# A change to a kernel

A Trainium2 kernel in raw Bass. Each change is traced through the code before it is run; then its result is given, and at the end why.

## The inputs

From the reference program:

~~~python
D_MODEL = 1024
BATCH = 1
SEQ = 512
DEPTH = 1
DEC_BATCH = 1
DEC_SEQ = 32
PAST_LEN = 128
CHUNK = 64
QBLOCK = 128
EPS = 1e-6
NEG_INF = -1e30
A_HEADS = 8
A_HEAD_DIM = 64
A_WIDTH = A_HEADS * A_HEAD_DIM
DECAY_LORA = 64
AAA_LORA = 64
GATE_LORA = 160
A_COLS = 3 * A_WIDTH + DECAY_LORA + AAA_LORA + GATE_LORA
GN_EPS = 64e-5
SPLIT_A = (A_WIDTH, 2 * A_WIDTH, 3 * A_WIDTH, 3 * A_WIDTH + DECAY_LORA,
           3 * A_WIDTH + DECAY_LORA + AAA_LORA)
B_HEADS = 4
B_HEAD_DIM = 64
B_VDIM = 2 * B_HEAD_DIM
B_QK_WIDTH = B_HEADS * 2 * B_HEAD_DIM
B_V_WIDTH = B_HEADS * B_VDIM
B_COLS = 2 * B_QK_WIDTH + B_V_WIDTH
GATE_COLS = 2 * D_MODEL
N_IN = A_COLS + B_COLS + GATE_COLS
SPLIT_IN = (A_COLS, A_COLS + B_QK_WIDTH, A_COLS + 2 * B_QK_WIDTH, A_COLS + B_COLS)
D_FF = ((8 * D_MODEL + 3 * 256 - 1) // (3 * 256)) * 256
kernel_name = 'rwkv7_diffattn_gated_streaming_encoder'
~~~

The reference program's inputs, by name, type and shape:

~~~text
x_prompt: float32 [1, 512, 1024]
x_sample: float32 [1, 32, 1024]
cache_k: float32 [1, 1, 128, 4, 2, 64]
cache_v: float32 [1, 1, 128, 4, 128]
state_wkv: float32 [1, 1, 8, 64, 64]
state_shift: float32 [1, 1, 1, 1824]
norm_mix_pre: float32 [1, 1024]
norm_mix_post: float32 [1, 1024]
norm_ffn_pre: float32 [1, 1024]
norm_ffn_post: float32 [1, 1024]
w_in: float32 [1, 1024, 5408]
b_gate: float32 [1, 2048]
rwkv_mu: float32 [1, 1824]
rwkv_w0: float32 [1, 512]
rwkv_w2: float32 [1, 64, 512]
rwkv_a0: float32 [1, 512]
rwkv_a2: float32 [1, 64, 512]
rwkv_g2: float32 [1, 160, 512]
rwkv_k_k: float32 [1, 512]
rwkv_k_a: float32 [1, 512]
rwkv_r_k: float32 [1, 8, 64]
rwkv_ln_w: float32 [1, 512]
rwkv_ln_b: float32 [1, 512]
diff_lq1: float32 [1, 64]
diff_lk1: float32 [1, 64]
diff_lq2: float32 [1, 64]
diff_lk2: float32 [1, 64]
diff_subln: float32 [1, 128]
w_out_a: float32 [1, 512, 1024]
w_out_b: float32 [1, 512, 1024]
w_o: float32 [1, 1024, 1024]
w_ffn_in: float32 [1, 1024, 5632]
w_ffn_out: float32 [1, 2816, 1024]
~~~

## The kernel

This version passes the check below. Parts that the changes do not touch are left out, as marked.

~~~python
import math
from contextlib import ExitStack
import numpy as np
import concourse.bass as bass
from concourse import mybir
ALU = mybir.AluOpType
ACT = mybir.ActivationFunctionType
AX = mybir.AxisListType
F32 = mybir.dt.float32
F32R = mybir.dt.float32r
P = 128
D = 1024
KT = D // P
SEQ, DEC, PAST = 512, 32, 128
TOK = SEQ + DEC
HALF = TOK // 2
J = TOK + 1
JS = SEQ + 1
CHUNK = 64
NCH = SEQ // CHUNK
EPS = 1e-6
NEG = -1e30
AH, AD = 8, 64
AW = AH * AD
CT = AW // P
GATE_LORA = 160
A_COLS = 3 * AW + 64 + 64 + GATE_LORA
GN_EPS = 64e-5
BH, BD_, BV = 4, 64, 128
BW = BH * BV
N_IN = A_COLS + 3 * BW + 2 * D
D_FF = ((8 * D + 3 * 256 - 1) // (3 * 256)) * 256
FT = D_FF // P
LAM_INIT = 0.8 - 0.6 * math.exp(0.0)
SCALE = BD_ ** -0.5
DECAY = math.exp(-0.5)
LEVELS = [2, 4, 8, 16, 32]
TILES = [(t * P, P) for t in range(SEQ // P)] + [(SEQ, DEC)]
NT = len(TILES)
SAMPLE = NT - 1
NC = 15
CCOL = [min(P * i, A_COLS - P) for i in range(NC)]
CR, CK, CV, CWA, CG, CG2 = 0, 4, 8, 12, 13, 14
G2P = P - 32
PV_SHIFT, PV_MU, PV_W0, PV_A0, PV_KK, PV_KA, PV_RK, PV_LNW, PV_LNB, PV_BG = 0, 15, 30, 34, 38, 42, 46, 50, 54, 58
PV_N = PV_BG + 2 * KT
K_ID, K_SC = 0, P
K_M0 = K_SC + 2 * P
K_LV = K_M0 + P
K_BD = K_LV + len(LEVELS) * 64
K_I64 = K_BD + P
K_SCAN = K_I64 + 64
K_N = K_SCAN + J
# ... lines 54 to 71 left out
DENSE = [("qkv", i) for i in range(12)] + [("c", i) for i in range(NC)]
# ... lines 73 to 76 left out
BLOCK = {d: n for n, d in enumerate(DENSE)}
DOWN_PARTS = [(0, 8), (8, 7), (15, 7)]
UNITS, SEGS = [], []
# ... lines 80 to 91 left out
UNIT_END = {u: max(n for n, s in enumerate(SEGS) if s[0] == u) + 1 for u in range(len(UNITS))}
BLOCK_END = {d: max(n for n, s in enumerate(SEGS) if s[1:] == d) + 1 for d in DENSE}
UNIT_OF = {}
# ... lines 95 to 99 left out
WKV = [(t, g) for t in range(NT) for g in range(2)]
def levels(t):
    return range(len(LEVELS) if t < SAMPLE else len(LEVELS) - 1)
def schedule():
    def dense(kind, i, part=0, parts=1):
        return ("dense", kind, i, part, parts)
    def skew(n, *stages):
        return [(st, i - k) for i in range(n + len(stages) - 1) for k, st in enumerate(stages) if 0 <= i - k < n]
# ... lines 108 to 127 left out
    for st in skew(NT, "oA", "ofin"):
# ... lines 129 to 144 left out
    def filler(n):
        out, fill[:n] = fill[:n], []
        return out
    for t in range(NT):
        s += [("init",)] if t == SAMPLE else []
        for st in ("tok", "sb", "sk"):
            s += [("w", st, t, g) for g in range(2)]
        s += filler(1)
        for st in ("x0", "gv"):
            s += [("w", st, t, g) for g in range(2)]
        for lv in levels(t):
            for st in ("wm", "wd", "wt"):
                s += [(st, lv, t, g) for g in range(2)]
        s += filler(1)
        for st in ("wu", "ef", "chain0", "q", "ya"):
            s += [("w", st, t, g) for g in range(2)]
        s += filler(2 if t == 0 else 1)
        for st in ("yb",) + (("chain1",) if t < SAMPLE else ()):
# ... lines 163 to 166 left out
    s += [("ymean", c) for c in range(CT)] + [("yvar", c) for c in range(CT)] + [("yfin", c) for c in range(CT)]
    s += [dense("outA", i) for i in range(8)]
    for r, kind in enumerate(("wo", "down")):
        for i in range(8):
            s += [dense(kind, i)] + ([("ztok", r, i - 1)] if i else [])
        s += [("ztok", r, 7)]
        s += skew(NT, "zA0", "zB", "zC") + [("ffn",)] if r == 0 else [("zA1", t) for t in range(NT)]
    return s
SCHEDULE = schedule()
def fills(step):
# ... lines 177 to 209 left out
    if k in ("ymean", "yvar"):
        return ["m0", "m1"]
    if k == "yfin":
        return ["g0", "g1"]
# ... lines 214 to 216 left out
FILL = {}
# ... lines 218 to 220 left out
def encoder_kernel(nc, i_, o_):
# ... lines 222 to 224 left out
    def sb(name, shape, dt=F32, at=ctx):
        return at.enter_context(nc.sbuf_tensor(name, shape, dt))
    def sem(name):
        return ctx.enter_context(nc.semaphore(name))
# ... lines 229 to 231 left out
    gain = sb("gain", [P, D])
    pv = sb("pv", [P, PV_N])
    pvh = sb("pvh", [P, PV_N])
    ident = sb("ident", [P, P])
    ssq = sb("ssq", [P, NT])
    rms = sb("rms", [P, NT])
    rstd = sb("rstd", [P, NT])
    cst = sb("cst", [P, K_N], at=phase2)
# ... lines 240 to 242 left out
    g2a = sb("g2a", [P, AW], at=phase2)
    g2b = sb("g2b", [P, AW], at=phase2)
# ... lines 245 to 247 left out
    C = sb("C", [P, NC, J + 1], at=phase2)
    dtmp = sb("dtmp", [P, J], at=phase2)
    mb = sb("mb", [P, 8, TOK], at=phase2)
# ... lines 251 to 255 left out
    X = sb("X", [P, 2, 4, P], at=phase2)
    XT = sb("XT", [P, 2, 4, P], at=phase2)
# ... lines 258 to 285 left out
    AR = sb("AR", [P, CT, 2, J], at=region)
    bonus = sb("bonus", [P, CT, J], at=region)
    ga = sb("ga", [P, 8, TOK], at=region)
    inner = ExitStack()
# ... lines 290 to 301 left out
    y_hi = sb("y_hi", [P, CT, TOK], F32R, at=inner)
    y_lo = sb("y_lo", [P, CT, TOK], F32R, at=inner)
    mixt = sb("mixt", [P, TOK], at=inner)
# ... lines 305 to 307 left out
    S = sb("S", [P, FT, 2, TOK], F32R)
    x1 = sb("x1", [P, NT, D])
# ... lines 310 to 313 left out
    h2_lo = sb("h2_lo", [P, KT, TOK], F32R)
    ftmp = z[:, :, :].rearrange("p t n -> p (t n)")
    f_t, f_s = ftmp[:, 0:TOK], ftmp[:, TOK:2 * TOK]
    dps = [ctx.enter_context(nc.psum_tensor(f"dense{i}", [P, 2, 512], F32)) for i in range(2)]
    side = [ctx.enter_context(nc.psum_tensor(f"side{i}", [P, 512], F32)) for i in range(4)]
# ... lines 319 to 326 left out
    stored = sem("stored")
    kout_stored = [sem(f"kout_stored{i}") for i in range(2)]
    names = """ident_loaded x_sq x_normed x_hi cst_loaded small_loaded att_loaded gain_loaded lam_prod lam_exp
        params_done smax sattn o_rms o_scaled o_hi_done last_done shifted lora_a kinv shift_set rw_w rw_kk ksq ksqrt
        rw_g rw_p rw_gm rw_e2 rw_bo rw_done zeroed init_loaded xt_init x_upd st_bd
        y_sq y_hi_done y_done mixed mix_hi mix_done gain_used x1_loaded gain2_loaded zrms zres xrms xnorm z_hi
        f_tanh f_hi f_lo"""
    s_ = {n: sem(n) for n in names.split()}
    x_sems = [sem(f"x_loaded{t}") for t in range(NT)]
    def bank(step, f):
        return side[FILL[(step, f)] % 4]
    def open_bank(pe, step, f):
        n = FILL[(step, f)]
        if n >= 4:
            pe.wait_ge(drained[n % 4], n // 4)
        return side[n % 4]
    def full_bank(eng, step, f):
        n = FILL[(step, f)]
        eng.wait_ge(filled, n + 1)
        return side[n % 4]
    def drain_sem(step, f):
        return drained[FILL[(step, f)] % 4]
    def landed(eng, step, f):
        n = FILL[(step, f)]
        eng.wait_ge(drained[n % 4], n // 4 + 1)
    def block_full(eng, d):
        eng.wait_ge(seg_done, BLOCK_END[d])
        return dps[BLOCK[d] % 2]
    def block_sem(d):
        return dense_read[BLOCK[d] % 2]
    def block_landed(eng, d):
        eng.wait_ge(dense_read[BLOCK[d] % 2], BLOCK[d] // 2 + 1)
    class Chain:
        def __init__(self, eng, s):
            self.eng, self.s, self.count = eng, s, {}
        def __call__(self, ins):
            self.mark(ins, self.s, "")
        def mark(self, ins, s, name):
            self.count[name] = self.count.get(name, 0) + 1
            ins.then_inc(s, 1)
            self.eng.wait_ge(s, self.count[name])
    def x_rows(t):
        return i_["x_prompt"][0, t * P:(t + 1) * P, :] if t < SAMPLE else i_["x_sample"][0, :, :]
    def y_rows(t):
        return o_["y_prompt"][0, t * P:(t + 1) * P, :] if t < SAMPLE else o_["y_sample"][0, :, :]
    w_in = i_["w_in"][0].rearrange("(k p) n -> p k n", p=P)
# ... lines 373 to 379 left out
    def st_count(t, ch, g):
        return 4 * t + 2 * ch + g + 1
    def key_tiles(t):
        return [(kt * P, P) for kt in range(t + 1)] if t < SAMPLE else [(0, PAST), (PAST, DEC)]
    def chunks(t):
        return [(c, CHUNK) for c in range(2)] if t < SAMPLE else [(0, DEC)]
    def first(t):
        return TILES[t][0] if t < SAMPLE else JS
    N_SMALL, N_ATT = 16, 7
    @block.sync
    def _(sp):
        def rows(ap2, r0, n):
            sp.dma_start(pv_rows[r0:r0 + n, :], ap2).then_inc(s_["small_loaded"], 16)
        def load_parameters():
            sp.dma_start(cst[:, :], i_["cst"][:, :]).then_inc(s_["cst_loaded"], 16)
            for ap1, r0 in ((i_["state_shift"][0, 0, 0], PV_SHIFT), (i_["rwkv_mu"][0], PV_MU)):
                rows(ap1[0:14 * P].rearrange("(r c) -> r c", c=P), r0, 14)
# ... lines 397 to 402 left out
            sp.dma_start(wa2[64:P, :], i_["rwkv_a2"][0]).then_inc(s_["small_loaded"], 16)
            sp.dma_start(g2a[:, :], i_["rwkv_g2"][0, 0:P, :]).then_inc(s_["small_loaded"], 16)
            sp.dma_start(g2b[G2P:P, :], i_["rwkv_g2"][0, P:GATE_LORA, :]).then_inc(s_["small_loaded"], 16)
            sp.dma_start(ck_in[:, :], i_["cache_k"][0, 0].rearrange("t h n d -> t (h n d)")).then_inc(s_["att_loaded"], 16)
            sp.dma_start(cv[:, :], i_["cache_v"][0, 0].rearrange("t h e -> t (h e)")).then_inc(s_["att_loaded"], 16)
# ... lines 408 to 446 left out
        def split(slot):
            nc.gpsimd.tensor_scalar(w_hi[:, slot, :], w_raw[:, slot, :], 1.0, 0.0, ALU.mult, ALU.add).then_inc(hi_split, 1)
        def split_lo(slot):
            nc.gpsimd.tensor_tensor(w_lo[:, slot, :], w_raw[:, slot, :], w_hi[:, slot, :].bitcast(F32),
                                    ALU.subtract).then_inc(w_split, 1)
        def unit(u):
            pool.wait_ge(raw_loaded[u % 2], 16 * (u // 2 + 1))
            if u >= 2:
                pool.wait_ge(seg_done, UNIT_END[u - 2])
            split(u % 2)
            pool.wait_ge(hi_split, u + 1)
            split_lo(u % 2)
# ... lines 459 to 471 left out
    def ffn_mm(pe, three, b, u):
        for n in range(KT):
            ins = three(dps[b % 2], w_hi[:, u % 2, n * P:(n + 1) * P], w_lo[:, u % 2, n * P:(n + 1) * P],
                        h2_hi[:, n, :], h2_lo[:, n, :], n == 0, n == KT - 1)
        ins.then_inc(seg_done, 1)
    def wkv_pe(pe, step, transposes, close):
        t, g = step[2], step[3]
        n, j0 = TILES[t][1], first(t)
        heads = [(c, p) for c in range(2) for p in range(2)]
        if step[0] in ("wm", "wd", "wt"):
# ... lines 482 to 508 left out
        st = step[1]
# ... lines 510 to 516 left out
        elif st in ("sb", "sk"):
# ... lines 518 to 558 left out
        elif st in ("chain0", "chain1"):
# ... lines 560 to 600 left out
    def _(pe):
        count = [0]
        def close(ins, step, f):
            assert FILL[(step, f)] == count[0], (step, f)
            count[0] += 1
            ins.then_inc(filled, 1)
        def three(acc, whi, wlo, rhi, rlo, first, final):
            for n, (w, r) in enumerate(((whi, rhi), (whi, rlo), (wlo, rhi))):
                for hf in range(2):
                    ins = pe.matmul(acc[:, hf, 0:HALF], w, r[:, hf * HALF:(hf + 1) * HALF],
                                    start=first and n == 0, stop=final and n == 2)
            return ins
        def dense(kind, i, part, nparts):
            d = (kind, i)
            b = BLOCK[d]
            if kind in ("qkv", "c") and b == 0:
                landed(pe, ("normB", SAMPLE), "n1")
            if kind == "outB":
                landed(pe, ("ofin", SAMPLE), "o")
            if kind == "outA":
                pe.wait_ge(s_["y_done"], 2 * CT)
            if kind == "wo":
                pe.wait_ge(s_["mix_done"], 8)
            if kind == "down":
                pe.wait_ge(s_["f_lo"], FT)
            if b >= 2 and part == 0:
                pe.wait_ge(dense_read[b % 2], b // 2)
            acc = dps[b % 2]
            parts = UNIT_OF[d]
            for p, (u, seg) in enumerate(parts):
                pe.wait_ge(w_split, u + 1)
                if kind in ("outA", "outB"):
                    hi, lo = (y_hi, y_lo) if kind == "outA" else (o_hi, o_lo)
                    ops = [(k * 256 + (i % 2) * P, hi[:, k, :], lo[:, k, :]) for k in range(CT)]
                elif kind == "wo":
                    ops = [(k * P, S[:, k, 0, :], S[:, k, 1, :]) for k in range(KT)]
                elif kind == "down":
                    k0, kn = DOWN_PARTS[p]
                    ops = [(k * P, S[:, k0 + k, 0, :], S[:, k0 + k, 1, :]) for k in range(kn)]
                else:
                    ops = [(k * P, h_hi[:, k, :], h_lo[:, k, :]) for k in range(KT)]
                here = range(len(ops) * part // nparts, len(ops) * (part + 1) // nparts)
                for n in here:
                    c, rh, rl = ops[n]
                    ins = three(acc, w_hi[:, u % 2, c:c + P], w_lo[:, u % 2, c:c + P], rh, rl,
                                p == 0 and n == 0, p == len(parts) - 1 and n == len(ops) - 1)
                if part == nparts - 1:
                    ins.then_inc(seg_done, 1)
        def transposes(step, f, pieces):
            b = open_bank(pe, step, f)
            for c0, src in pieces:
                n, m = src.shape[0], src.shape[1]
                ins = pe.transpose(b[0:m, c0:c0 + n], src, ident[0:n, 0:n])
            close(ins, step, f)
        pe.wait_ge(s_["ident_loaded"], 16)
        for step in SCHEDULE:
# ... lines 657 to 758 left out
            elif k in ("ymean", "yvar"):
                c = step[1]
                if k == "ymean":
                    landed(pe, ("w", "yb", SAMPLE, c // 2), "y")
                    src = AR[:, c, 1, :]
                else:
                    pe.wait_ge(s_["y_sq"], c + 1)
                    src = AR[:, c, 0, :]
                for i, (a, b_) in enumerate(((0, HALF), (HALF, J))):
                    b = open_bank(pe, step, f"m{i}")
                    close(pe.matmul(b[:, 0:b_ - a], cst[:, K_BD:K_BD + P], src[:, a:b_], start=True, stop=True),
                          step, f"m{i}")
            elif k == "yfin":
                c = step[1]
                for i, (a, b_) in enumerate(((0, HALF), (HALF, J))):
                    b = open_bank(pe, step, f"g{i}")
                    pe.matmul(b[:, 0:b_ - a], g2a[:, c * P:(c + 1) * P], C[:, CG, 1 + a:1 + b_], start=True, stop=False)
                    close(pe.matmul(b[:, 0:b_ - a], g2b[G2P:P, c * P:(c + 1) * P], C[G2P:P, CG2, 1 + a:1 + b_],
                                    start=False, stop=True), step, f"g{i}")
# ... lines 778 to 782 left out
            elif k == "zC":
                t, n = step[1], TILES[step[1]][1]
                pe.wait_ge(s_["xnorm"], t + 1)
                for i in range(2):
                    transposes(step, f"n{i}", [(kk * n, z[0:n, t, (4 * i + kk) * P:(4 * i + kk + 1) * P])
# ... lines 788 to 803 left out
    def _(act):
        A = Chain(act, ach)
        n_stored = [0]
        f_act = nc.scalar.activation
        def store(dst, src):
            act.dma_start(dst, src).then_inc(stored, 16)
            n_stored[0] += 1
        def drain(ins, step, f):
            ins.then_inc(drain_sem(step, f), 1)
        def halves(hi, step, f, t0, n, name, k0):
            b = full_bank(act, step, f)
            f_act(hi[:, k0:k0 + 4, t0:t0 + n], b[:, 0:4 * n].rearrange("p (k n) -> p k n", k=4), ACT.Copy).then_inc(
                s_[name], 1)
        act.dma_start(ident[:, :], i_["cst"][:, K_ID:K_ID + P]).then_inc(s_["ident_loaded"], 16)
        for step in SCHEDULE:
            k = step[0]
# ... lines 820 to 901 left out
            elif k == "ksquare":
                c = step[1]
                act.wait_ge(s_["shifted"], NC)
                if c == 0:
                    landed(act, ("ofin", SAMPLE), "o")
                    act.wait_ge(stored, 16 * n_stored[0])
                    for m in range(2):
                        act.wait_ge(kout_stored[m], 16 * (3 - m))
                A.mark(f_act(AR[:, c, 0, :], C[:, CK + c, 1:1 + J], ACT.Square, scale=pv[:, PV_KK + c:PV_KK + c + 1]),
                       s_["ksq"], "ksq")
            elif k == "krsqrt":
                act.wait_ge(s_["kinv"], CT)
                for c in range(CT):
                    A.mark(f_act(AR[:, c, 0, :], AR[:, c, 0, :], ACT.Sqrt), s_["ksqrt"], "ksqrt")
# ... lines 916 to 941 left out
            elif k == "init0":
                act.wait_ge(s_["zeroed"], 1)
                src = i_["state_wkv"][0, 0].rearrange("(c p) v k -> p v c k", p=2)
                for p in range(2):
                    act.dma_start(sio[64 * p:64 * p + 64, :, 64 * p:64 * p + 64], src[p]).then_inc(s_["init_loaded"], 16)
            elif k == "w":
                _, st, t, g = step
# ... lines 949 to 974 left out
            elif k == "final":
                _, t, g = step
                b = full_bank(act, step, "f")
                act.wait_ge(stored, 16 * n_stored[0])
                bv = b[:, 0:2 * P].rearrange("p (c k) -> p c k", c=2)
                A(f_act(sout[0:64, :, :], bv[0:64, :, 0:64], ACT.Copy))
# ... lines 981 to 984 left out
            elif k == "yvar":
                c = step[1]
                for i, (a, b_) in enumerate(((0, HALF), (HALF, J))):
                    b = full_bank(act, step, f"m{i}")
                    drain(f_act(AR[:, c, 0, a:b_], b[:, 0:b_ - a], ACT.Sqrt, scale=1.0 / AD, bias=GN_EPS), step, f"m{i}")
            elif k == "yfin":
                c = step[1]
                landed(act, step, "g1")
                if c == 0:
                    act.wait_ge(stored, 16 * n_stored[0])
                A.mark(f_act(y_hi[:, c, 0:SEQ], AR[:, c, 1, 0:SEQ], ACT.Copy), s_["y_hi_done"], "y_hi_done")
                A.mark(f_act(y_hi[:, c, SEQ:TOK], AR[:, c, 1, JS:J], ACT.Copy), s_["y_hi_done"], "y_hi_done")
            elif k in ("zA0", "zA1"):
                r, t = int(k[-1]), step[1]
                n = TILES[t][1]
                landed(act, ("ztok", r, 7), "z0")
                landed(act, ("ztok", r, 7), "z1")
                A(f_act(dps[0][0:n, :, :], z[0:n, t, :].rearrange("p (a b) -> p a b", a=2), ACT.Square,
                        accum_out=ssq[0:n, t:t + 1]))
                A.mark(f_act(rms[0:n, t:t + 1], ssq[0:n, t:t + 1], ACT.Sqrt, scale=1.0 / D, bias=EPS), s_["zrms"], "zrms")
                if r:
                    for u in [t - 1] * (t > 0) + [t] * (t == SAMPLE):
                        act.wait_ge(s_["zres"], NT + u + 1)
                        store(y_rows(u), z[0:TILES[u][1], u, :])
            elif k == "zB":
                t = step[1]
                n = TILES[t][1]
                act.wait_ge(s_["zres"], t + 1)
                A(f_act(dps[0][0:n, :, :], x1[0:n, t, :].rearrange("p (a b) -> p a b", a=2), ACT.Square,
                        accum_out=ssq[0:n, t:t + 1]))
                A.mark(f_act(rms[0:n, t:t + 1], ssq[0:n, t:t + 1], ACT.Sqrt, scale=1.0 / D, bias=EPS), s_["xrms"], "xrms")
                if t == SAMPLE:
                    act.dma_start(gain[:, :], i_["norm_ffn_post"][0].partition_broadcast(P)).then_inc(s_["gain_loaded"], 16)
            elif k == "zC":
                for i in range(2):
                    halves(h2_hi, step, f"n{i}", *TILES[step[1]], "z_hi", 4 * i)
            elif k == "ffn":
                pa, pb_ = dps[FFN_BLOCK0 % 2], dps[(FFN_BLOCK0 + 1) % 2]
                def pair(j, before):
                    act.wait_ge(seg_done, j * 2 + (FFN_SEG0 + 1))
                    if before:
                        act.wait_ge(dense_read[FFN_BLOCK0 % 2], j + FFN_BLOCK0 // 2)
                    f_act(f_t.rearrange("p (a b) -> p a b", a=2), pa[:, :, 0:HALF], ACT.Tanh, scale=0.5).then_inc(
                        s_["f_tanh"], 1)
                    act.wait_ge(dense_read[(FFN_BLOCK0 + 1) % 2], j + ((FFN_BLOCK0 + 1) // 2 + 1))
                    dst = S[:, bass.ds(j, 1), 0, :] if before else S[:, 0:1, 0, :]
                    f_act(dst, f_s.unsqueeze(1), ACT.Copy, scale=0.5).then_inc(s_["f_hi"], 1)
                pair(0, False)
                with act.Fori(1, FT) as j:
                    pair(j, True)
            elif k == "dense":
# ... lines 1036 to 1039 left out
                if kind in ("outA", "outB"):
                    if kind == "outA":
                        act.wait_ge(s_["mixed"], i + 1)
                        f_act(S[:, i, 0, :], mixt[:, :], ACT.Copy, scale=0.5).then_inc(s_["mix_hi"], 1)
                    continue
                acc = block_full(act, d)
                if kind == "qkv":
                    f_act(qkv[:, i, :].rearrange("p (a b) -> p a b", a=2), acc[:, :, 0:HALF], ACT.Copy).then_inc(
                        block_sem(d), 1)
                elif kind == "c":
                    f_act(C[:, i, 1:1 + HALF], acc[:, 0, 0:HALF], ACT.Copy)
                    f_act(C[:, i, 1 + HALF:1 + SEQ], acc[:, 1, 0:SEQ - HALF], ACT.Copy)
                    f_act(C[:, i, 1 + JS:1 + J], acc[:, 1, SEQ - HALF:HALF], ACT.Copy).then_inc(block_sem(d), 1)
                elif kind in ("gA", "gB"):
                    col = PV_BG + i + (KT if kind == "gB" else 0)
                    dst = (mb if kind == "gB" else ga)[:, i, :].rearrange("p (a b) -> p a b", a=2)
                    f_act(dst, acc[:, :, 0:HALF], ACT.Tanh, scale=0.5, bias=pvh[:, col:col + 1]).then_inc(block_sem(d), 1)
                elif kind in ("wo", "down"):
                    if d == ("wo", 0):
                        act.wait_ge(s_["mix_done"], 8)
                        for t in range(NT):
                            act.dma_start(x1[0:TILES[t][1], t, :], x_rows(t)).then_inc(s_["x1_loaded"], 16)
                        act.dma_start(gain[:, :], i_["norm_mix_post"][0].partition_broadcast(P)).then_inc(
                            s_["gain_loaded"], 16)
                        act.dma_start(gain2[:, :], i_["norm_ffn_pre"][0].partition_broadcast(P)).then_inc(
                            s_["gain2_loaded"], 16)
                    if i:
                        full_bank(act, ("ztok", int(kind == "down"), i - 1), "z1")
                    f_act(zT[:, :].rearrange("p (a b) -> p a b", a=2), acc[:, :, 0:HALF], ACT.Copy).then_inc(block_sem(d), 1)
        act.wait_ge(stored, 16 * n_stored[0])
        act.wait_ge(kout_stored[0], 16 * 3)
        act.wait_ge(kout_stored[1], 16 * 2)
    @block.vector
    def _(dve):
        V = Chain(dve, vch)
        vec = nc.vector
        def drain(ins, step, f):
            ins.then_inc(drain_sem(step, f), 1)
        def rw_slots(c):
            return [tmp[:, sl, :] for sl in (3 * (c % 2), 3 * (c % 2) + 1, 3 * (c % 2) + 2, 6, 7, 8)]
        def low(hi, lo, step, f, t0, n, name, count, k0):
            b = full_bank(dve, step, f)
            dve.wait_ge(s_[name], count)
            drain(vec.tensor_tensor(lo[:, k0:k0 + 4, t0:t0 + n], b[:, 0:4 * n].rearrange("p (k n) -> p k n", k=4),
                                    hi[:, k0:k0 + 4, t0:t0 + n].bitcast(F32), ALU.subtract), step, f)
        for step in SCHEDULE:
# ... lines 1086 to 1091 left out
            elif k == "normA":
# ... lines 1093 to 1096 left out
                if t == 0:
                    dve.wait_ge(s_["gain_loaded"], 16)
                if t >= 2:
                    full_bank(dve, ("normB", t - 2), "n1")
# ... lines 1101 to 1292 left out
            elif k == "ymean":
                c = step[1]
                for i, (a, b_) in enumerate(((0, HALF), (HALF, J))):
                    b = full_bank(dve, step, f"m{i}")
                    drain(vec.scalar_tensor_tensor(out=AR[:, c, 1, a:b_], in0=b[:, 0:b_ - a], scalar=-1.0 / AD,
                                                   in1=AR[:, c, 1, a:b_], op0=ALU.mult, op1=ALU.add), step, f"m{i}")
                landed(dve, step, "m0")
                landed(dve, step, "m1")
                V.mark(vec.tensor_tensor(AR[:, c, 0, :], AR[:, c, 1, :], AR[:, c, 1, :], ALU.mult), s_["y_sq"], "y_sq")
            elif k == "yfin":
                c = step[1]
                y = AR[:, c, 1, :]
                landed(dve, ("yvar", c), "m0")
                landed(dve, ("yvar", c), "m1")
                V(vec.reciprocal(AR[:, c, 0, :], AR[:, c, 0, :]))
                V(vec.tensor_tensor(y, y, AR[:, c, 0, :], ALU.mult))
                V(vec.tensor_scalar(y, y, pv[:, PV_LNW + c:PV_LNW + c + 1], pv[:, PV_LNB + c:PV_LNB + c + 1], ALU.mult, ALU.add))
                V(vec.tensor_tensor(y, y, bonus[:, c, :], ALU.add))
                for i, (a, b_) in enumerate(((0, HALF), (HALF, J))):
                    b = full_bank(dve, step, f"g{i}")
                    drain(vec.tensor_tensor(AR[:, c, 1, a:b_], b[:, 0:b_ - a], AR[:, c, 1, a:b_], ALU.mult), step, f"g{i}")
                landed(dve, step, "g0")
                landed(dve, step, "g1")
                for i, (a, b_, u) in enumerate(((0, SEQ, 0), (SEQ, TOK, JS))):
                    dve.wait_ge(s_["y_hi_done"], 2 * c + i + 1)
                    V.mark(vec.tensor_tensor(y_lo[:, c, a:b_], AR[:, c, 1, u:u + b_ - a], y_hi[:, c, a:b_].bitcast(F32),
                                             ALU.subtract), s_["y_done"], "y_done")
            elif k == "ztok":
                _, r, i = step
                b = full_bank(dve, step, "z0")
                drain(vec.tensor_copy(z[:, 0:4, i * P:(i + 1) * P], b[:, 0:512].rearrange("p (t n) -> p t n", t=4)), step, "z0")
                b = full_bank(dve, step, "z1")
                drain(vec.tensor_copy(z[0:DEC, SAMPLE, i * P:(i + 1) * P], b[0:DEC, 0:P]), step, "z1")
            elif k in ("zA0", "zA1"):
                r, t = int(k[-1]), step[1]
                n = TILES[t][1]
                if t == 0:
                    dve.wait_ge(s_["gain_loaded"], 16 * (2 + r))
                    dve.wait_ge(s_["x1_loaded"], 16 * NT)
                dve.wait_ge(s_["zrms"], NT * r + t + 1)
                V(vec.reciprocal(rstd[0:n, t:t + 1], rms[0:n, t:t + 1]))
                V(vec.scalar_tensor_tensor(out=z[0:n, t, :], in0=z[0:n, t, :], scalar=rstd[0:n, t:t + 1],
                                           in1=gain[0:n, :], op0=ALU.mult, op1=ALU.mult))
                dst = x1 if r == 0 else z
                V.mark(vec.tensor_tensor(dst[0:n, t, :], x1[0:n, t, :], z[0:n, t, :], ALU.add), s_["zres"], "zres")
            elif k == "zB":
                t = step[1]
                n = TILES[t][1]
                if t == 0:
                    dve.wait_ge(s_["gain2_loaded"], 16)
                dve.wait_ge(s_["xrms"], t + 1)
                V(vec.reciprocal(rstd[0:n, t:t + 1], rms[0:n, t:t + 1]))
                V.mark(vec.scalar_tensor_tensor(out=z[0:n, t, :], in0=x1[0:n, t, :], scalar=rstd[0:n, t:t + 1],
# ... lines 1346 to 1350 left out
            elif k == "ffn":
# ... lines 1352 to 1355 left out
                def pair(j, loop):
# ... lines 1357 to 1362 left out
                    dve.wait_ge(seg_done, j * 2 + (FFN_SEG0 + 2))
                    vec.tensor_tensor(fs2, fs2, dps[sb_][:, :, 0:HALF], ALU.mult).then_inc(dense_read[sb_], 1)
                    dve.wait_ge(dense_read[sb_], j + (b0 + 1))
                    dve.wait_ge(s_["f_hi"], j + 1)
                    hi = S[:, bass.ds(j, 1), 0, :] if loop else S[:, 0:1, 0, :]
                    lo = S[:, bass.ds(j, 1), 1, :] if loop else S[:, 0:1, 1, :]
                    vec.scalar_tensor_tensor(out=lo, in0=f_s.unsqueeze(1), scalar=0.5, in1=hi.bitcast(F32), op0=ALU.mult,
                                             op1=ALU.subtract).then_inc(s_["f_lo"], 1)
                pair(0, False)
                with dve.Fori(1, FT) as j:
                    pair(j, True)
            elif k == "dense":
# ... lines 1375 to 1378 left out
                if kind == "outB":
# ... lines 1380 to 1382 left out
                    vec.scalar_tensor_tensor(out=m2, in0=m2, scalar=1.0, in1=acc[:, :, 0:HALF], op0=ALU.add,
                                             op1=ALU.mult).then_inc(block_sem(d), 1)
                elif kind == "outA":
                    block_landed(dve, ("gA", i))
                    acc = block_full(dve, d)
                    vec.scalar_tensor_tensor(out=mixt[:, :].rearrange("p (a b) -> p a b", a=2),
                                             in0=ga[:, i, :].rearrange("p (a b) -> p a b", a=2), scalar=1.0,
                                             in1=acc[:, :, 0:HALF], op0=ALU.add, op1=ALU.mult).then_inc(block_sem(d), 1)
                    block_landed(dve, d)
                    block_landed(dve, ("outB", i))
                    V.mark(vec.tensor_tensor(mixt[:, :], mixt[:, :], mb[:, i, :], ALU.add), s_["mixed"], "mixed")
                    dve.wait_ge(s_["mix_hi"], i + 1)
                    V.mark(vec.scalar_tensor_tensor(out=S[:, i, 1, :], in0=mixt[:, :], scalar=0.5,
                                                    in1=S[:, i, 0, :].bitcast(F32), op0=ALU.mult, op1=ALU.subtract),
                           s_["mix_done"], "mix_done")
    ctx.close()
_INS = ["x_prompt", "x_sample", "cache_k", "cache_v", "state_wkv", "state_shift", "norm_mix_pre", "norm_mix_post",
# ... lines 1400 to 1402 left out
_OUTS = [("y_prompt", (1, SEQ, D)), ("y_sample", (1, DEC, D)), ("k_prompt", (1, 1, SEQ, BH, 2, BD_)),
# ... lines 1404 to 1406 left out
def kernel(**inputs):
# ... lines 1408 to 1410 left out
    arrays, ins, outs = {}, {}, {}
    for name in _INS:
        a = np.ascontiguousarray(inputs[name])
        arrays[f"in_{name}"] = a
        ins[name] = nc.dram_tensor(f"in_{name}", a.shape, F32, kind="ExternalInput").ap()
    arrays["in_cst"] = constants()
    ins["cst"] = nc.dram_tensor("in_cst", (P, K_N), F32, kind="ExternalInput").ap()
    for name, shape in _OUTS:
        outs[name] = nc.dram_tensor(f"out_{name}", shape, F32, kind="ExternalOutput").ap()
# ... lines 1420 to 1423 left out
~~~

## The check

Each version is built for the chip and then run in the instruction-level simulator with its race detector on. The run must end, and the outputs must be finite and agree with the reference within bounds. A version can fail by a data race, a semaphore race, a deadlock, NaN or inf, wrong values, a read of memory that it has not written, or a refusal by the build. The simulator fills memory that was never written with NaN and refuses most reads of bytes that still belong to an earlier tile.

## Change 1, to the kernel above

~~~diff
--- before.py
+++ after.py
@@ -149,12 +149,15 @@
         s += [("init",)] if t == SAMPLE else []
         for st in ("tok", "sb", "sk"):
             s += [("w", st, t, g) for g in range(2)]
+        s += [("ymean", t - 1, g) for g in range(2)] if t else []
         s += filler(1)
         for st in ("x0", "gv"):
             s += [("w", st, t, g) for g in range(2)]
+        s += [("yvar", t - 1, g) for g in range(2)] if t else []
         for lv in levels(t):
             for st in ("wm", "wd", "wt"):
                 s += [(st, lv, t, g) for g in range(2)]
+            s += [("yfin", t - 1, lv)] if t and lv < 2 else []
         s += filler(1)
         for st in ("wu", "ef", "chain0", "q", "ya"):
             s += [("w", st, t, g) for g in range(2)]
@@ -164,12 +167,12 @@
         if t >= SAMPLE - 1:
             s += [("final", t, g) for g in range(2)]
     assert not fill
-    s += [("ymean", c) for c in range(CT)] + [("yvar", c) for c in range(CT)] + [("yfin", c) for c in range(CT)]
+    s += [(st, SAMPLE, g) for st in ("ymean", "yvar", "yfin") for g in range(2)] + [("ysplit", c) for c in range(CT)]
     s += [dense("outA", i) for i in range(8)]
     for r, kind in enumerate(("wo", "down")):
         for i in range(8):
             s += [dense(kind, i)] + ([("ztok", r, i - 1)] if i else [])
-        s += [("ztok", r, 7)]
+        s += [("ztok", r, 7), ("zS", r)]
         s += skew(NT, "zA0", "zB", "zC") + [("ffn",)] if r == 0 else [("zA1", t) for t in range(NT)]
     return s
 SCHEDULE = schedule()
@@ -208,9 +211,9 @@
     if k == "final":
         return ["f"]
     if k in ("ymean", "yvar"):
-        return ["m0", "m1"]
+        return ["m"]
     if k == "yfin":
-        return ["g0", "g1"]
+        return ["g"]
     if k == "ztok":
         return ["z0", "z1"]
     return []
@@ -236,6 +239,7 @@
     ssq = sb("ssq", [P, NT])
     rms = sb("rms", [P, NT])
     rstd = sb("rstd", [P, NT])
+    zsq = sb("zsq", [P, NT, KT])
     cst = sb("cst", [P, K_N], at=phase2)
     pv_rows = sb("pv_rows", [PV_N, P], at=phase2)
     oka = sb("oka", [P, CT], at=phase2)
@@ -301,7 +305,6 @@
     inner.close()
     y_hi = sb("y_hi", [P, CT, TOK], F32R, at=inner)
     y_lo = sb("y_lo", [P, CT, TOK], F32R, at=inner)
-    mixt = sb("mixt", [P, TOK], at=inner)
     inner.close()
     region.close()
     phase2.close()
@@ -329,7 +332,7 @@
     names = """ident_loaded x_sq x_normed x_hi cst_loaded small_loaded att_loaded gain_loaded lam_prod lam_exp
         params_done smax sattn o_rms o_scaled o_hi_done last_done shifted lora_a kinv shift_set rw_w rw_kk ksq ksqrt
         rw_g rw_p rw_gm rw_e2 rw_bo rw_done zeroed init_loaded xt_init x_upd st_bd
-        y_sq y_hi_done y_done mixed mix_hi mix_done gain_used x1_loaded gain2_loaded zrms zres xrms xnorm z_hi
+        y_sq y_hi_done y_done mixed mix_hi mix_done gain_used x1_loaded gain2_loaded z_sq z_sum zrms zres xrms xnorm z_hi
         f_tanh f_hi f_lo"""
     s_ = {n: sem(n) for n in names.split()}
     x_sems = [sem(f"x_loaded{t}") for t in range(NT)]
@@ -757,24 +760,25 @@
                 pe.wait_ge(s_["st_bd"], st_count(t, len(chunks(t)) - 1, g))
                 transposes(step, "f", [(c * P, mbd[:, g, len(chunks(t)) % 2, c, :]) for c in range(2)])
             elif k in ("ymean", "yvar"):
-                c = step[1]
+                _, t, g = step
+                n, j0 = TILES[t][1], first(t)
                 if k == "ymean":
-                    landed(pe, ("w", "yb", SAMPLE, c // 2), "y")
-                    src = AR[:, c, 1, :]
+                    landed(pe, ("w", "yb", t, g), "y")
                 else:
-                    pe.wait_ge(s_["y_sq"], c + 1)
-                    src = AR[:, c, 0, :]
-                for i, (a, b_) in enumerate(((0, HALF), (HALF, J))):
-                    b = open_bank(pe, step, f"m{i}")
-                    close(pe.matmul(b[:, 0:b_ - a], cst[:, K_BD:K_BD + P], src[:, a:b_], start=True, stop=True),
-                          step, f"m{i}")
+                    pe.wait_ge(s_["y_sq"], 2 * t + g + 1)
+                b = open_bank(pe, step, "m")
+                close(pe.matmul(b[:, 0:2 * n].rearrange("p (c i) -> p c i", c=2), cst[:, K_BD:K_BD + P],
+                                AR[:, 2 * g:2 * g + 2, int(k == "ymean"), j0:j0 + n], start=True, stop=True), step, "m")
             elif k == "yfin":
-                c = step[1]
-                for i, (a, b_) in enumerate(((0, HALF), (HALF, J))):
-                    b = open_bank(pe, step, f"g{i}")
-                    pe.matmul(b[:, 0:b_ - a], g2a[:, c * P:(c + 1) * P], C[:, CG, 1 + a:1 + b_], start=True, stop=False)
-                    close(pe.matmul(b[:, 0:b_ - a], g2b[G2P:P, c * P:(c + 1) * P], C[G2P:P, CG2, 1 + a:1 + b_],
-                                    start=False, stop=True), step, f"g{i}")
+                _, t, g = step
+                n, j0 = TILES[t][1], first(t)
+                b = open_bank(pe, step, "g")
+                for c in range(2):
+                    o0 = (2 * g + c) * P
+                    pe.matmul(b[:, c * n:(c + 1) * n], g2a[:, o0:o0 + P], C[:, CG, 1 + j0:1 + j0 + n], start=True, stop=False)
+                    ins = pe.matmul(b[:, c * n:(c + 1) * n], g2b[G2P:P, o0:o0 + P], C[G2P:P, CG2, 1 + j0:1 + j0 + n],
+                                    start=False, stop=True)
+                close(ins, step, "g")
             elif k == "ztok":
                 _, r, i = step
                 block_landed(pe, ("wo" if r == 0 else "down", i))
@@ -982,30 +986,41 @@
                 landed(act, step, "f")
                 store(o_["wkv_prompt" if t < SAMPLE else "wkv_sample"][0, 0, 4 * g:4 * g + 4].rearrange(
                     "(c p) v k -> (p v) c k", p=2), sout[:, :, :])
+            elif k == "ymean":
+                _, t, g = step
+                n, j0 = TILES[t][1], first(t)
+                landed(act, step, "m")
+                A.mark(f_act(AR[:, 2 * g:2 * g + 2, 0, j0:j0 + n], AR[:, 2 * g:2 * g + 2, 1, j0:j0 + n], ACT.Square),
+                       s_["y_sq"], "y_sq")
             elif k == "yvar":
+                _, t, g = step
+                n, j0 = TILES[t][1], first(t)
+                b = full_bank(act, step, "m")
+                drain(f_act(AR[:, 2 * g:2 * g + 2, 0, j0:j0 + n], b[:, 0:2 * n].rearrange("p (c i) -> p c i", c=2), ACT.Sqrt,
+                            scale=1.0 / AD, bias=GN_EPS), step, "m")
+            elif k == "ysplit":
                 c = step[1]
-                for i, (a, b_) in enumerate(((0, HALF), (HALF, J))):
-                    b = full_bank(act, step, f"m{i}")
-                    drain(f_act(AR[:, c, 0, a:b_], b[:, 0:b_ - a], ACT.Sqrt, scale=1.0 / AD, bias=GN_EPS), step, f"m{i}")
-            elif k == "yfin":
-                c = step[1]
-                landed(act, step, "g1")
-                if c == 0:
-                    act.wait_ge(stored, 16 * n_stored[0])
+                landed(act, ("yfin", SAMPLE, c // 2), "g")
                 A.mark(f_act(y_hi[:, c, 0:SEQ], AR[:, c, 1, 0:SEQ], ACT.Copy), s_["y_hi_done"], "y_hi_done")
                 A.mark(f_act(y_hi[:, c, SEQ:TOK], AR[:, c, 1, JS:J], ACT.Copy), s_["y_hi_done"], "y_hi_done")
-            elif k in ("zA0", "zA1"):
-                r, t = int(k[-1]), step[1]
-                n = TILES[t][1]
-                landed(act, ("ztok", r, 7), "z0")
-                landed(act, ("ztok", r, 7), "z1")
-                A(f_act(dps[0][0:n, :, :], z[0:n, t, :].rearrange("p (a b) -> p a b", a=2), ACT.Square,
-                        accum_out=ssq[0:n, t:t + 1]))
-                A.mark(f_act(rms[0:n, t:t + 1], ssq[0:n, t:t + 1], ACT.Sqrt, scale=1.0 / D, bias=EPS), s_["zrms"], "zrms")
-                if r:
-                    for u in [t - 1] * (t > 0) + [t] * (t == SAMPLE):
-                        act.wait_ge(s_["zres"], NT + u + 1)
-                        store(y_rows(u), z[0:TILES[u][1], u, :])
+            elif k == "ztok":
+                _, r, i = step
+                b = full_bank(act, step, "z0")
+                for t in range(SAMPLE):
+                    ins = f_act(f_s[:, t * P:(t + 1) * P], b[:, t * P:(t + 1) * P], ACT.Square, accum_out=zsq[:, t, i:i + 1])
+                A.mark(ins, s_["z_sq"], "z_sq")
+                b = full_bank(act, step, "z1")
+                A.mark(f_act(f_s[0:DEC, 0:P], b[0:DEC, 0:P], ACT.Square, accum_out=zsq[0:DEC, SAMPLE, i:i + 1]),
+                       s_["z_sq"], "z_sq")
+            elif k == "zS":
+                r = step[1]
+                for i, (n, a, b_) in enumerate(((P, 0, SAMPLE), (DEC, SAMPLE, NT))):
+                    act.wait_ge(s_["z_sum"], 2 * r + i + 1)
+                    A.mark(f_act(rms[0:n, a:b_], ssq[0:n, a:b_], ACT.Sqrt, scale=1.0 / D, bias=EPS), s_["zrms"], "zrms")
+            elif k == "zA1":
+                t = step[1]
+                act.wait_ge(s_["zres"], NT + t + 1)
+                store(y_rows(t), z[0:TILES[t][1], t, :])
             elif k == "zB":
                 t = step[1]
                 n = TILES[t][1]
@@ -1040,7 +1055,7 @@
                 if kind in ("outA", "outB"):
                     if kind == "outA":
                         act.wait_ge(s_["mixed"], i + 1)
-                        f_act(S[:, i, 0, :], mixt[:, :], ACT.Copy, scale=0.5).then_inc(s_["mix_hi"], 1)
+                        f_act(S[:, i, 0, :], mb[:, i, :], ACT.Copy, scale=0.5).then_inc(s_["mix_hi"], 1)
                     continue
                 acc = block_full(act, d)
                 if kind == "qkv":
@@ -1057,12 +1072,12 @@
                 elif kind in ("wo", "down"):
                     if d == ("wo", 0):
                         act.wait_ge(s_["mix_done"], 8)
-                        for t in range(NT):
-                            act.dma_start(x1[0:TILES[t][1], t, :], x_rows(t)).then_inc(s_["x1_loaded"], 16)
                         act.dma_start(gain[:, :], i_["norm_mix_post"][0].partition_broadcast(P)).then_inc(
                             s_["gain_loaded"], 16)
                         act.dma_start(gain2[:, :], i_["norm_ffn_pre"][0].partition_broadcast(P)).then_inc(
                             s_["gain2_loaded"], 16)
+                        for t in range(NT):
+                            act.dma_start(x1[0:TILES[t][1], t, :], x_rows(t)).then_inc(s_["x1_loaded"], 16)
                     if i:
                         full_bank(act, ("ztok", int(kind == "down"), i - 1), "z1")
                     f_act(zT[:, :].rearrange("p (a b) -> p a b", a=2), acc[:, :, 0:HALF], ACT.Copy).then_inc(block_sem(d), 1)
@@ -1291,50 +1306,62 @@
                 bv = b[0:n, 0:256].rearrange("p (h i) -> p h i", h=4)[:, :, 0:n // 2].rearrange("p h (b s) -> p h b s", s=s)
                 drain(vec.tensor_tensor(xv, xv, bv, ALU.subtract), step, "d")
             elif k == "ymean":
+                _, t, g = step
+                n, j0 = TILES[t][1], first(t)
+                b = full_bank(dve, step, "m")
+                y = AR[:, 2 * g:2 * g + 2, 1, j0:j0 + n]
+                drain(vec.scalar_tensor_tensor(out=y, in0=b[:, 0:2 * n].rearrange("p (c i) -> p c i", c=2), scalar=-1.0 / AD,
+                                               in1=y, op0=ALU.mult, op1=ALU.add), step, "m")
+            elif k == "yfin":
+                _, t, g = step
+                n, j0 = TILES[t][1], first(t)
+                y, rs = (AR[:, 2 * g:2 * g + 2, u, j0:j0 + n] for u in (1, 0))
+                landed(dve, ("yvar", t, g), "m")
+                V(vec.reciprocal(rs, rs))
+                V(vec.tensor_tensor(y, y, rs, ALU.mult))
+                for c in (2 * g, 2 * g + 1):
+                    yc = AR[:, c, 1, j0:j0 + n]
+                    ins = vec.tensor_scalar(yc, yc, pv[:, PV_LNW + c:PV_LNW + c + 1], pv[:, PV_LNB + c:PV_LNB + c + 1],
+                                            ALU.mult, ALU.add)
+                V(ins)
+                V(vec.tensor_tensor(y, y, bonus[:, 2 * g:2 * g + 2, j0:j0 + n], ALU.add))
+                b = full_bank(dve, step, "g")
+                ins = vec.tensor_tensor(y, b[:, 0:2 * n].rearrange("p (c i) -> p c i", c=2), y, ALU.mult)
+                drain(ins, step, "g")
+            elif k == "ysplit":
                 c = step[1]
-                for i, (a, b_) in enumerate(((0, HALF), (HALF, J))):
-                    b = full_bank(dve, step, f"m{i}")
-                    drain(vec.scalar_tensor_tensor(out=AR[:, c, 1, a:b_], in0=b[:, 0:b_ - a], scalar=-1.0 / AD,
-                                                   in1=AR[:, c, 1, a:b_], op0=ALU.mult, op1=ALU.add), step, f"m{i}")
-                landed(dve, step, "m0")
-                landed(dve, step, "m1")
-                V.mark(vec.tensor_tensor(AR[:, c, 0, :], AR[:, c, 1, :], AR[:, c, 1, :], ALU.mult), s_["y_sq"], "y_sq")
-            elif k == "yfin":
-                c = step[1]
-                y = AR[:, c, 1, :]
-                landed(dve, ("yvar", c), "m0")
-                landed(dve, ("yvar", c), "m1")
-                V(vec.reciprocal(AR[:, c, 0, :], AR[:, c, 0, :]))
-                V(vec.tensor_tensor(y, y, AR[:, c, 0, :], ALU.mult))
-                V(vec.tensor_scalar(y, y, pv[:, PV_LNW + c:PV_LNW + c + 1], pv[:, PV_LNB + c:PV_LNB + c + 1], ALU.mult, ALU.add))
-                V(vec.tensor_tensor(y, y, bonus[:, c, :], ALU.add))
-                for i, (a, b_) in enumerate(((0, HALF), (HALF, J))):
-                    b = full_bank(dve, step, f"g{i}")
-                    drain(vec.tensor_tensor(AR[:, c, 1, a:b_], b[:, 0:b_ - a], AR[:, c, 1, a:b_], ALU.mult), step, f"g{i}")
-                landed(dve, step, "g0")
-                landed(dve, step, "g1")
                 for i, (a, b_, u) in enumerate(((0, SEQ, 0), (SEQ, TOK, JS))):
                     dve.wait_ge(s_["y_hi_done"], 2 * c + i + 1)
-                    V.mark(vec.tensor_tensor(y_lo[:, c, a:b_], AR[:, c, 1, u:u + b_ - a], y_hi[:, c, a:b_].bitcast(F32),
-                                             ALU.subtract), s_["y_done"], "y_done")
+                    vec.tensor_tensor(y_lo[:, c, a:b_], AR[:, c, 1, u:u + b_ - a], y_hi[:, c, a:b_].bitcast(F32),
+                                      ALU.subtract).then_inc(s_["y_done"], 1)
             elif k == "ztok":
                 _, r, i = step
-                b = full_bank(dve, step, "z0")
-                drain(vec.tensor_copy(z[:, 0:4, i * P:(i + 1) * P], b[:, 0:512].rearrange("p (t n) -> p t n", t=4)), step, "z0")
-                b = full_bank(dve, step, "z1")
-                drain(vec.tensor_copy(z[0:DEC, SAMPLE, i * P:(i + 1) * P], b[0:DEC, 0:P]), step, "z1")
+                if i == 0:
+                    dve.wait_ge(s_["gain_loaded"], 16 * (2 + r))
+                gi = gain[:, i * P:(i + 1) * P]
+                dve.wait_ge(s_["z_sq"], 2 * (8 * r + i) + 1)
+                drain(vec.tensor_tensor(z[:, 0:4, i * P:(i + 1) * P], bank(step, "z0")[:, 0:512].rearrange(
+                    "p (t n) -> p t n", t=4), gi.unsqueeze(1).broadcast_to([P, 4, P]), ALU.mult), step, "z0")
+                dve.wait_ge(s_["z_sq"], 2 * (8 * r + i) + 2)
+                drain(vec.tensor_tensor(z[0:DEC, SAMPLE, i * P:(i + 1) * P], bank(step, "z1")[0:DEC, 0:P], gi[0:DEC],
+                                        ALU.mult), step, "z1")
+            elif k == "zS":
+                r = step[1]
+                for i, (n, a, b_) in enumerate(((P, 0, SAMPLE), (DEC, SAMPLE, NT))):
+                    V.mark(vec.tensor_reduce(ssq[0:n, a:b_], zsq[0:n, a:b_, :], AX.X, ALU.add), s_["z_sum"], "z_sum")
+                dve.wait_ge(s_["zrms"], 2 * r + 2)
+                V(vec.reciprocal(rstd[:, 0:SAMPLE], rms[:, 0:SAMPLE]))
+                V(vec.reciprocal(rstd[0:DEC, SAMPLE:NT], rms[0:DEC, SAMPLE:NT]))
             elif k in ("zA0", "zA1"):
                 r, t = int(k[-1]), step[1]
                 n = TILES[t][1]
                 if t == 0:
-                    dve.wait_ge(s_["gain_loaded"], 16 * (2 + r))
                     dve.wait_ge(s_["x1_loaded"], 16 * NT)
-                dve.wait_ge(s_["zrms"], NT * r + t + 1)
-                V(vec.reciprocal(rstd[0:n, t:t + 1], rms[0:n, t:t + 1]))
-                V(vec.scalar_tensor_tensor(out=z[0:n, t, :], in0=z[0:n, t, :], scalar=rstd[0:n, t:t + 1],
-                                           in1=gain[0:n, :], op0=ALU.mult, op1=ALU.mult))
+                    landed(dve, ("ztok", r, 7), "z0")
+                    landed(dve, ("ztok", r, 7), "z1")
                 dst = x1 if r == 0 else z
-                V.mark(vec.tensor_tensor(dst[0:n, t, :], x1[0:n, t, :], z[0:n, t, :], ALU.add), s_["zres"], "zres")
+                vec.scalar_tensor_tensor(out=dst[0:n, t, :], in0=z[0:n, t, :], scalar=rstd[0:n, t:t + 1],
+                                         in1=x1[0:n, t, :], op0=ALU.mult, op1=ALU.add).then_inc(s_["zres"], 1)
             elif k == "zB":
                 t = step[1]
                 n = TILES[t][1]
@@ -1385,16 +1412,17 @@
                 elif kind == "outA":
                     block_landed(dve, ("gA", i))
                     acc = block_full(dve, d)
-                    vec.scalar_tensor_tensor(out=mixt[:, :].rearrange("p (a b) -> p a b", a=2),
-                                             in0=ga[:, i, :].rearrange("p (a b) -> p a b", a=2), scalar=1.0,
-                                             in1=acc[:, :, 0:HALF], op0=ALU.add, op1=ALU.mult).then_inc(block_sem(d), 1)
+                    ga2 = ga[:, i, :].rearrange("p (a b) -> p a b", a=2)
+                    vec.scalar_tensor_tensor(out=ga2, in0=ga2, scalar=1.0, in1=acc[:, :, 0:HALF], op0=ALU.add,
+                                             op1=ALU.mult).then_inc(block_sem(d), 1)
                     block_landed(dve, d)
                     block_landed(dve, ("outB", i))
-                    V.mark(vec.tensor_tensor(mixt[:, :], mixt[:, :], mb[:, i, :], ALU.add), s_["mixed"], "mixed")
-                    dve.wait_ge(s_["mix_hi"], i + 1)
-                    V.mark(vec.scalar_tensor_tensor(out=S[:, i, 1, :], in0=mixt[:, :], scalar=0.5,
-                                                    in1=S[:, i, 0, :].bitcast(F32), op0=ALU.mult, op1=ALU.subtract),
-                           s_["mix_done"], "mix_done")
+                    V.mark(vec.tensor_tensor(mb[:, i, :], ga[:, i, :], mb[:, i, :], ALU.add), s_["mixed"], "mixed")
+                    for m in [i - 1] * (i > 0) + [i] * (i == 7):
+                        dve.wait_ge(s_["mix_hi"], m + 1)
+                        vec.scalar_tensor_tensor(out=S[:, m, 1, :], in0=mb[:, m, :], scalar=0.5,
+                                                 in1=S[:, m, 0, :].bitcast(F32), op0=ALU.mult,
+                                                 op1=ALU.subtract).then_inc(s_["mix_done"], 1)
     ctx.close()
 _INS = ["x_prompt", "x_sample", "cache_k", "cache_v", "state_wkv", "state_shift", "norm_mix_pre", "norm_mix_post",
         "norm_ffn_pre", "norm_ffn_post", "w_in", "b_gate", "rwkv_mu", "rwkv_w0", "rwkv_w2", "rwkv_a0", "rwkv_a2",
~~~

### Trace

**Step 1. The diff, in order.**
- `schedule`: `ymean`, `yvar`, `yfin` become per (tile, group), tile t-1 interleaved into tile t; `ysplit` per c; `zS` after each last `ztok`.
- `fills`: one bank each, "m" or "g", in place of two.
- Buffers: `zsq` [P, 5, 8] added (160 B per partition); `mixt` removed. Semaphores `z_sq`, `z_sum` added.
- PE: `ymean`/`yvar` matmuls over two c; `yfin` two accumulation pairs in one bank.
- ACT: `ymean` Square, `yvar` Sqrt, `ysplit` copies, `ztok` Squares into `f_s` and `zsq`, `zS` Sqrt, `zA1` store; `zA0` work removed; `mb` replaces `mixt`; x1 loads follow the gain loads.
- DVE: the same steps, `ztok` multiplies by `gain`, `zS` reduces, `zA` is one instruction, and outA's low half runs one block late.

**Step 2. Shapes and banks of the y steps.** For t=0, n=128 and j0=0, so `b[:, 0:2*n]` is 256 fp32, inside one 512-fp32 bank. For t=4, n=32 and j0=`JS`=513, so columns 513..544 of J=545. In `yfin`, c=0 opens columns 0..n-1 and completes them (`stop=True`) before c=1 starts. The PSUM page says a starting matmul clears bits and not data, and c=0 needs no further add. The sums survive.

**Step 3. Do ACT and DVE collide on AR?** The DVE subtracts the mean and drains "m". ACT `ymean` does `landed(act, step, "m")` and then squares, making `y_sq` 2t+g+1. PE `yvar` waits for exactly `2 * t + g + 1`: 1 for (0,0), 6 for (2,1), 10 for (4,1). ACT `yvar` overwrites AR slot 0 after `filled`, so after that matmul has read it. The DVE `yfin` waits on `landed(dve, ("yvar", t, g), "m")`. Each link has its wait. Column 512 is skipped, and `ysplit` reads only 0:512 and 513:545.

**Step 4. Chained DVE work in `yfin`.** The two `tensor_scalar` instructions touch different c; `V(ins)` waits on the second's completion, and the queue is strict FIFO. The bonus add follows. `ysplit` on ACT waits for the "g" drain of (SAMPLE, c//2): c=0,1 on group 0, c=2,3 on group 1. Earlier tiles' drains precede on the same DVE. `y_done` still reaches 8 = 2*CT.

**Step 5. Which wait left with the old `yfin`?** `if c == 0: act.wait_ge(stored, 16 * n_stored[0])` is gone. The last `final` issues a DMA that reads `sout`, and nothing printed waits on `stored` again until the end. `y_hi` and later `S` reuse closed stack space. The allocation of `sout` is in a left-out part, so whether those bytes overlap stays open. This is a possible race, not a proved one.

**Step 6. outA.** `ga2` is updated in place after `block_landed(dve, ("gA", i))`. `mb[:, i, :]` receives the sum, guarded by landed outA and outB. ACT copies it after `mixed` i+1. At i=1 the DVE finishes m=0 after `mix_hi` 1; at i=7 it does m=6 and m=7. `mix_done` reaches 8, which PE `wo` and the ACT loads need.

**Step 7. `ztok` banks and gain.** ACT reads bank z0, increments `z_sq` to 2(8r+i)+1, and then the DVE reads the bank; the same holds for z1 with +2. Two engines never share the bank. With r=0, i=0 the values are 1 and 2; i=4 gives 9 and 10; r=1, i=7 gives 31 and 32. `gain_loaded` 32 and then 48 matches one load per phase. `zS` needs no extra wait, since the last `z_sq` was awaited. `z_sum` is 1, 2, 3, 4 and `zrms` 2, 4.

**Step 8. Where does ACT's Square output go?** It goes to `f_s[:, t * P:(t + 1) * P]`. The definitions are `ftmp = z[:, :, :].rearrange("p t n -> p (t n)")` and `f_s = ftmp[:, TOK:2 * TOK]`. So `f_s` is flat elements 544..1087 of `z`, whose tile row is 1024 elements long. The four writes cover flat 544..1055, which is `z[:, 0, 544:1024]` and `z[:, 1, 0:32]`. In the same step the DVE stores live results in `z[:, 0:4, i*P:(i+1)*P]`. Before the change `f_s` was used by the ffn, when `z` was scratch; here `z` is being filled.

**Step 9. Is the overlap ordered?** At r=0, i=0 the DVE writes `z[:, 1, 0:128]` after `z_sq` 1. At i=1 ACT writes `z[:, 1, 0:32]` with t=3. ACT's only wait there is `full_bank` of ztok 1. PE's fill waits on ACT's evacuation of wo 1 and on `open_bank`, whose bank was last used four fills earlier, by `yfin` of SAMPLE. The ACT evacuations wait on `full_bank` of ztok i-1 (PE), not on its drain. No link requires the DVE's i=0 write to be complete. From wo 2 on, the PE `wo` blocks wait on `dense_read` raised by ACT. So the two writes of `z[:, 1, 0:32]` are unordered. The same holds at i=5: ACT writes flat 544..1055 while only the DVE's i=3 drain is implied, and the DVE's i=4 write covers `z[:, 0, 512:640]`.

**Step 10. What if timing keeps them apart?** The last ACT step, i=7, rewrites flat 544..1055 with squares. The DVE's i=7 restores only columns 896..1023. Columns 544..895 of tile 0 and 0..31 of tile 1 hold squares of zT data when `zA0` reads them. The values would be wrong on every schedule.

**Step 11. The rest of z.** `zA0` does wait for both ztok drains. `rstd` is waited through V. `zA1` stores wait for `zres` NT+t+1. Nothing further opens here.

**Step 12. Weighing.** The unordered writes to `z` through `f_s` are certain from printed lines, and the race detector should meet them at ztok 1 of the first phase, before any output comparison. The dropped `stored` wait may be met even earlier and is also a data race. Wrong values would come behind both. The forecast is a data race.

Verdict before the run: it fails with a data race (chance of passing: 3 in 100).

### Result

The version failed with a data race.

~~~text
RaceCondition: Single-core race (core 0)
WRITE(z) without proper synchronization with prior op WRITE(z) which is DVE instruction #780, but this WRITE is only synchronized with DVE instructions through #779.
Prior Instruction I-10818 : DVE TensorTensor wait:S[z_sq]>=1 out=[dt.float32@z_set:[[5120, 128], [1024, 4], [1, 128]]] in=[dt.float32@side1_set:[[512, 128], [1, 512]], dt.float32@gain_set:[[1024, 128], [0, 4], [1, 128]]] op=AluOpType.mult  update:S[drained1]++1
Current Instruction I-8843 : ACT Activation out=[dt.float32@z_set+928:[[5120, 128], [1, 128]], dt.float32@zsq_set+25:[[40, 128], [1, 1]]] in=[dt.float32@side3_set+384:[[512, 128], [1, 128]], 0, 1, 0] func=ActivationFunctionType.Square  update:S[z_sq]++1
~~~

## Trying a fix

Step 9 found this fault. The prior write is the DVE's `ztok` 0 multiply after `z_sq` 1; the current write is ACT's t=3 Square of `ztok` 1: `z` offset 928 is 544 plus 384, and `zsq` offset 25 is t=3, i=1. The Square's discarded output needs storage outside live `z`.

~~~diff
--- before.py
+++ after.py
@@ -316,4 +316,5 @@
     h2_hi = sb("h2_hi", [P, KT, TOK], F32R)
     h2_lo = sb("h2_lo", [P, KT, TOK], F32R)
+    zscr = sb("zscr", [P, SEQ])
     ftmp = z[:, :, :].rearrange("p t n -> p (t n)")
     f_t, f_s = ftmp[:, 0:TOK], ftmp[:, TOK:2 * TOK]
@@ -1002,4 +1003,6 @@
                 c = step[1]
                 landed(act, ("yfin", SAMPLE, c // 2), "g")
+                if c == 0:
+                    act.wait_ge(stored, 16 * n_stored[0])
                 A.mark(f_act(y_hi[:, c, 0:SEQ], AR[:, c, 1, 0:SEQ], ACT.Copy), s_["y_hi_done"], "y_hi_done")
                 A.mark(f_act(y_hi[:, c, SEQ:TOK], AR[:, c, 1, JS:J], ACT.Copy), s_["y_hi_done"], "y_hi_done")
@@ -1008,8 +1011,8 @@
                 b = full_bank(act, step, "z0")
                 for t in range(SAMPLE):
-                    ins = f_act(f_s[:, t * P:(t + 1) * P], b[:, t * P:(t + 1) * P], ACT.Square, accum_out=zsq[:, t, i:i + 1])
+                    ins = f_act(zscr[:, t * P:(t + 1) * P], b[:, t * P:(t + 1) * P], ACT.Square, accum_out=zsq[:, t, i:i + 1])
                 A.mark(ins, s_["z_sq"], "z_sq")
                 b = full_bank(act, step, "z1")
-                A.mark(f_act(f_s[0:DEC, 0:P], b[0:DEC, 0:P], ACT.Square, accum_out=zsq[0:DEC, SAMPLE, i:i + 1]),
+                A.mark(f_act(zscr[0:DEC, 0:P], b[0:DEC, 0:P], ACT.Square, accum_out=zsq[0:DEC, SAMPLE, i:i + 1]),
                        s_["z_sq"], "z_sq")
             elif k == "zS":
~~~

Both Square outputs leave `z`, so neither the unordered write nor the wrong values of step 10 remain. `zscr` adds 2048 bytes per partition after the early buffers close; the total is likely near 210,000 of about 212,800 bytes. The restored `stored` wait protects reuse of `sout`, which step 5 left open, and adds no count. The main risks are left-out allocations and a second fault among the steps after `ztok` 1, which have not yet run. Chance of passing: 70 in 100.

The patched version passed the check.

The run confirms that squares sent to `zscr` leave no race that the check finds and correct values; no chip ran it. The patch cures the fault. It gives up 2048 bytes per partition. The `stored` wait in `ysplit` adds order, and no run tested it alone. That it protects the reuse of `sout` is, like the space total, a guess at left-out allocations.

## Why change 1 failed

The rule comes from the message and the check: two engines' writes of the same bytes need a wait between them, even when one result is discarded. Before the change `zA0` and `zA1` squared only after both `ztok` drains, with the discarded output in `dps[0]`, outside `z`. A chip would be harmed (not run): columns 544..767 of tile 0 and 0..31 of tile 1 are lost even in lucky order, and the Trainium skill's overview calls unsynchronised access to the same memory a real hazard.

The trace in hindsight. The forecast was right; steps 8 and 9 decided it.

Step 10 overstates "Columns 544..895 of tile 0": opening the i=7 bank implies only the i=5 drain, so a late i=6 store may restore 768..895. Columns 544..767 and tile 1's 0..31 are certain, so its conclusion stands.

Step 12 says the dropped `stored` wait "is also a data race", which step 5 had left open because the allocation of `sout` is left out. The first run got as far as `ztok` 1 and reported no such race. The patched version restores the wait, so its pass does not settle whether later reuse needed it.

To carry over. When a change sends an unwanted output to an existing scratch name, expand the name to its base buffer and flat range. Then check whether any of those bytes hold data that is still needed, and whether another engine touches them with no wait in between.
